# A change to a kernel

A Trainium2 kernel in raw Bass. Each change is traced through the code before it is run; then its result is given, and at the end why.

## The inputs

From the reference program:

~~~python
D_MODEL = 1024
BATCH = 1
SEQ = 256
DEPTH = 2
N_MIXERS = 2
N_CONV_LAYERS = (DEPTH + 1) // 2
N_ATTN_LAYERS = DEPTH // 2
D_FF = 2816
CONV_WIDTH = 31
DIFF_HEAD_DIM = 64
N_DIFF_HEADS = D_MODEL // (2 * DIFF_HEAD_DIM)
Q_BLOCK = 128
EPS = 1e-6
kernel_name = "hybrid_conformer_conv_diff_attn_macaron"
_drawn_inputs = setup_inputs
def setup_inputs(seed: int = 0) -> dict:
    key = jax.random.key(seed)
    ks = jax.random.split(key, 24)
    D, F, W, H, d = D_MODEL, D_FF, CONV_WIDTH, N_DIFF_HEADS, DIFF_HEAD_DIM
    NC, NA = N_CONV_LAYERS, N_ATTN_LAYERS
    nrm = lambda k, shape, s: jax.random.normal(k, shape, jnp.float32) * s
    gain = lambda k, shape: 1.0 + nrm(k, shape, 0.02)
    return {
        "x": nrm(ks[0], (BATCH, SEQ, D), 1.0),
        "ffn_norm": gain(ks[1], (DEPTH, 2, D)),
        "ffn_w_in": nrm(ks[2], (DEPTH, 2, D, 2 * F), D ** -0.5),
        "ffn_w_out": nrm(ks[3], (DEPTH, 2, F, D), F ** -0.5),
        "mix_norm": gain(ks[4], (DEPTH, D)),
        "conv_w_in": nrm(ks[5], (NC, D, 2 * D), D ** -0.5),
        "conv_b_in": nrm(ks[6], (NC, 2 * D), 0.02),
        "conv_dw": nrm(ks[7], (NC, W, D), W ** -0.5),
        "conv_dw_b": nrm(ks[8], (NC, D), 0.02),
        "conv_ln_g": gain(ks[9], (NC, D)),
        "conv_ln_b": nrm(ks[10], (NC, D), 0.02),
        "conv_w_out": nrm(ks[11], (NC, D, D), D ** -0.5),
        "conv_b_out": nrm(ks[12], (NC, D), 0.02),
        "attn_w_qkv": nrm(ks[13], (NA, D, 3 * D), D ** -0.5),
        "attn_q_norm": gain(ks[14], (NA, d)),
        "attn_k_norm": gain(ks[15], (NA, d)),
        "attn_lq1": nrm(ks[16], (NA, d), 0.1),
        "attn_lk1": nrm(ks[17], (NA, d), 0.1),
        "attn_lq2": nrm(ks[18], (NA, d), 0.1),
        "attn_lk2": nrm(ks[19], (NA, d), 0.1),
        "attn_subln_g": gain(ks[20], (NA, 2 * d)),
        "attn_w_out": nrm(ks[21], (NA, D, D), D ** -0.5),
    }
def setup_inputs(seed=0):
    import zlib
    import numpy as np
    out = dict(_drawn_inputs(seed))
    spreads = {}
    factors = {'ffn_norm': 3.373,
     'mix_norm': 2.917,
     'conv_b_in': 3.73,
     'conv_ln_g': 3.484,
     'conv_ln_b': 3.742,
     'attn_q_norm': 7.459,
     'attn_k_norm': 7.827,
     'attn_subln_g': 6.488}
    for name, (base, spread) in spreads.items():
        noise = np.random.default_rng([zlib.crc32(name.encode()), seed]).standard_normal(out[name].shape)
        drawn = base * np.exp(spread * noise) if base else spread * noise
        out[name] = __import__('jax').numpy.asarray(drawn.astype(out[name].dtype))
    for name, factor in factors.items():
        out[name] = (out[name] * factor).astype(out[name].dtype)
    return out
~~~

## The kernel

This version passes the check below. Parts that the changes do not touch are left out, as marked.

~~~python
import math
from contextlib import ExitStack
import numpy as np
import concourse.bass as bass
from concourse import mybir
ALU = mybir.AluOpType
ACT = mybir.ActivationFunctionType
F32 = mybir.dt.float32
F32R = mybir.dt.float32r
AX_X = mybir.AxisListType.X
P = 128
D = 1024
T = 256
TT = T // P
KT = D // P
F = 2816
W = 31
PAD = W - 1
# ... lines 19 to 25 left out
CH = 256
FCH = F // CH
BANK = 512
UNIT = 2048
HALF = UNIT // 2
# ... lines 31 to 43 stand in the diff
UNIT0, CHUNK0, OUT0, FFN0 = [], [], [], []
_u = _c = _o = _f = 0
# ... lines 46 to 55 left out
CONV, ATTN = 1, 4
# ... lines 57 to 59 left out
POWER_AT = {key: n for n, key in enumerate(POWERS)}
GROUP = 4
# ... lines 62 to 70 stand in the diff
        def sem(name):
            return ctx.enter_context(nc.semaphore(name))
# ... lines 73 to 76 left out
        xg = sb("xg", [P, TT, D])
# ... lines 78 to 80 left out
        h_hi = sb("h_hi", [P, 2, 2, T], F32R)
        h_lo = sb("h_lo", [P, 2, 2, T], F32R)
# ... lines 83 to 85 left out
        ident = consts[:, 0:P]
        dist = consts[:, P:3 * P]
        ss = sb("ss", [P, 6, TT, 2])
# ... lines 89 to 95 stand in the diff
        pg = ctx.enter_context(nc.psum_tensor("pg", [P, 2, BANK], F32))
        pt = ctx.enter_context(nc.psum_tensor("pt", [P, 2, BANK], F32))
        at = 0
        ab = mix[:, at:at + TT * BANK].rearrange("p (t n) -> p t n", t=TT)
        at += TT * BANK
# ... lines 101 to 131 stand in the diff
        qT = mix[:, at:at + H * T].rearrange("p (h n) -> p h n", h=H)
        at += H * T
# ... lines 134 to 137 left out
        sc = mix[:, at:at + 2 * 2 * T].rearrange("p (s c n) -> p s c n", s=2, c=2)
        at += 2 * 2 * T
# ... lines 140 to 147 stand in the diff
        lam4 = small[:, 4:4 + 4 * DH].rearrange("p (a d) -> p a d", a=4)
        lsum = small[:, 260:262]
# ... lines 150 to 180 left out
        h_hi_done = sem("h_hi_done")
        h_lo_done = sem("h_lo_done")
# ... lines 183 to 196 stand in the diff
        sig_done = sem("sig_done")
        ab_done = sem("ab_done")
        u_turned = sem("u_turned")
        pad_zero = sem("pad_zero")
        u_placed = sem("u_placed")
        tap_done = sem("tap_done")
        c_turned = sem("c_turned")
        ln_b_set = sem("ln_b_set")
        ln_done = [sem(f"ln_done{t}") for t in range(TT)]
# ... lines 206 to 226 left out
        on_done = sem("on_done")
        on_turned = sem("on_turned")
# ... lines 229 to 244 stand in the diff
                return ffn_w_in[layer, which].rearrange("(k p) n -> p k n", p=P), F
            if kind == "conv":
                return conv_w_in[0].rearrange("(k p) n -> p k n", p=P), D
            return attn_w_qkv[0].rearrange("(k p) n -> p k n", p=P), None
        def w_out_source(s):
            kind, layer, which, _ = STAGES[s]
# ... lines 251 to 253 left out
        def _(sp):
# ... lines 255 to 257 left out
            def load_first(s, n, c, part, i=0):
                slot_free(n, i)
                src, apart = w_in_source(s)
                dst = raw[n % RAW][:].rearrange("p (k n) -> p k n", k=4)
                rows = slice(4 * part, 4 * part + 4)
                for g in range(2):
                    if apart is not None:
                        sp.dma_start(dst[:, :, g * CH:(g + 1) * CH],
                                     src[:, rows, bass.ds(c * CH + g * apart, CH)]).then_inc(raw_ready[n % RAW], 16)
                    else:
                        two = slice(4 * part + 2 * g, 4 * part + 2 * g + 2)
                        sp.dma_start(dst[:, 2 * g:2 * g + 2, :],
                                     src[:, two, bass.ds(QKV_CHUNKS[c] * BANK, BANK)]).then_inc(raw_ready[n % RAW], 16)
            def load_second(s, n, c, i=0):
                slot_free(n, i)
                src = w_out_source(s)
                dst = raw[n % RAW][:].rearrange("p (k n) -> p k n", k=2)
                for g in range(2):
                    sp.dma_start(dst[:, g:g + 1, :], src[:, bass.ds(c * 2 + g, 1), :]).then_inc(raw_ready[n % RAW], 16)
# ... lines 277 to 300 left out
            for half in range(2):
                for t in range(TT):
                    sp.wait_ge(x_ready, 4 * 5 + 2 * half + t + 1)
                    sp.dma_start(out[0, t * P:(t + 1) * P, half * BANK:(half + 1) * BANK],
                                 xs[:, t, half * BANK:(half + 1) * BANK]).then_inc(out_stored, 16)
            sp.wait_ge(out_stored, 16 * 4)
        @block.gpsimd
        def _(pool):
# ... lines 309 to 321 stand in the diff
                src, dst = {"turn": lambda: (msq[:, a, :], rstd[:, a, :]), "ln": lambda: (ln_v, ln_r),
                            "qk": lambda: (grp[:, t, :], grr[:, t, :]), "out": lambda: (grp[:, t, 0:GROUP], grr[:, t, 0:GROUP])}[kind]()
                if kind == "turn" and a == CONV:
                    for half in range(2):
                        pool.wait_ge(turned, 4 * CONV + 2 * half + 2)
# ... lines 327 to 329 left out
                pool.wait_ge(mean_done, n + 1)
                nc.gpsimd.tensor_tensor(dst, src, exponent[:, 0:src.shape[-1]], ALU.pow).then_inc(power_done, 1)
# ... lines 332 to 353 stand in the diff
                        for c in range(2):
                            for b, v in enumerate((attn_q_norm, attn_k_norm)):
                                pool.dma_start(gq[c * DH:(c + 1) * DH, b:b + 1],
                                               v[0].rearrange("(d a) -> d a", a=1)).then_inc(at_loaded, 16)
                        pool.dma_start(gs, attn_subln_g[0].rearrange("(d a) -> d a", a=1)).then_inc(at_loaded, 16)
# ... lines 359 to 361 left out
        def _(pe):
            def unit_ready(n, i=0):
                pe.wait_ge(lo_done, 2 * (n + 1) + i * 2 * RING)
            def products(dst, stat_hi, stat_lo, moves, first, last, begins, ends=None):
# ... lines 366 to 371 left out
                for j, (m_hi, _) in enumerate(moves):
                    mm = pe.matmul(dst[j], stat_lo, m_hi, start=False, stop=last)
                    if ends is not None:
                        mm.then_inc(ends, 1)
            def first_unit(n, part, banks, hooks={}, i=0, norm=None):
                if n:
                    unit_ready(n, i)
                else:
                    pe.wait_ge(lo_done, 1)
                hi, lo = w_hi[n % RING], w_lo[n % RING]
                pieces = [(k, t) for k in range(4) for t in range(TT)]
                if norm is not None:
                    pieces.sort(key=lambda piece: piece[1])
                for j, (k, t) in enumerate(pieces):
                    if j in hooks:
                        hooks[j]()
                    if norm is not None and k == 0:
                        pe.wait_ge(a_lo_done, 4 * norm + 2 * part + t + 1)
                    if n == 0 and j == 2:
                        unit_ready(n)
                    kt = 4 * part + k
                    cols = slice(k * BANK, (k + 1) * BANK)
                    tok = slice(t * P, (t + 1) * P)
                    end = kt == KT - 1
                    products([banks[t]], a_hi[:, kt, tok], a_lo[:, kt, tok], [(hi[:, cols], lo[:, cols])],
                             kt == 0, end, j == 0, chunk_done if end else None)
            def second_unit(s, n, left, first, last, hooks={}, i=0, by_tile=False):
                unit_ready(n, i)
                hi, lo = w_hi[n % RING], w_lo[n % RING]
                def part(k, t, halves, end, begins):
# ... lines 402 to 422 left out
            def turn(r, half, t):
                pe.wait_ge(xg_ready, 4 * r + 2 * half + t + 1)
                if half:
                    pe.wait_ge(a_lo_done, 4 * r + t + 1)
                for k in range(4):
# ... lines 428 to 442 stand in the diff
                banks0 = [acc[:, 2 * t, :] for t in range(TT)]
                def turn_hidden(c, i=0):
# ... lines 445 to 449 left out
                    mm.then_inc(hid_turned, 1)
                def hidden_ready(c, i=0):
# ... lines 452 to 458 stand in the diff
                    n = u + 2 + 3 * (c - 1)
                    first_unit(n, 0, banks, {4: lambda: turn_hidden(c - 1, 0)} if first else {}, i)
# ... lines 461 to 472 left out
            def conv(s):
                u, c0 = UNIT0[s], CHUNK0[s]
                chunks = STAGES[s][3]
# ... lines 476 to 482 stand in the diff
                                              hid[:, t, k * P:(k + 1) * P], ident)
                    mm.then_inc(u_turned, 1)
                for c in range(chunks):
                    banks = [(acc if c % 2 else pg)[:, t, :] for t in range(TT)]
                    if c >= 2:
                        pe.wait_ge(chunk_out, 2 * (c0 + c - 1))
                    if c == 0:
                        enter(s, banks)
# ... lines 491 to 533 stand in the diff
                    second_unit(s, u + 2 * chunks + w, a_left(w), w == 0, w == KT // 2 - 1)
            def attn(s):
# ... lines 536 to 644 left out
        def _(act):
# ... lines 646 to 652 left out
            def tick(n, i=0, mid=None):
                if n + AHEAD < UNITS:
                    round_half(n + AHEAD, 0, i)
                if mid is not None:
                    mid()
                if n + AHEAD < UNITS:
                    round_half(n + AHEAD, 1, i)
            def turn(r, half, t):
                act.wait_ge(turned, 4 * r + 2 * half + t + 1)
                nc.scalar.copy(a_hi[:, 4 * half:4 * half + 4, t * P:(t + 1) * P],
                               pt[:, t, :].rearrange("p (k n) -> p k n", k=4)).then_inc(a_hi_done, 1)
# ... lines 664 to 672 left out
            def enter(s):
                n = UNIT0[s] + AHEAD
                for half in range(2):
                    for t in range(TT):
                        turn(s, half, t)
                    for t in range(TT):
                        square(s, half, t)
                    round_half(n, half)
            def ffn(s):
                f, u, c0 = FFN0[s], UNIT0[s], CHUNK0[s]
                def gate(c, i=0):
                    for t in range(TT):
                        act.wait_ge(chunk_done, 2 * (c0 + c) + t + 1 + i * 4)
                        src = pg[:, t, 0:CH] if c else acc[:, 2 * t, 0:CH]
                        nc.scalar.activation(sil[:, t, :], src, ACT.Silu,
                                             scale=rstd[:, s, t:t + 1]).then_inc(silu_done, 1)
                def hidden(c, i=0):
                    act.wait_ge(hid_turned, FCH * f + c + 1 + i * 2)
                    nc.scalar.copy(h_hi[:, c % 2, :, :].rearrange("p k n -> p (k n)"), pt[:, 0, :]).then_inc(h_hi_done, 1)
# ... lines 692 to 707 left out
                if s:
                    tick(u + 1)
# ... lines 710 to 719 stand in the diff
                    n = u + 2 + 3 * (c - 1)
                    if not skip_first:
# ... lines 722 to 735 left out
            def conv(s):
                u, c0 = UNIT0[s], CHUNK0[s]
# ... lines 738 to 765 stand in the diff
                        tick(u + 2 * c, 0, lambda: place(c - 1))
# ... lines 767 to 788 stand in the diff
                tick(u + 2 * chunks)
                for w in range(1, 4):
                    tick(u + 2 * chunks + w)
            def attn(s):
                u, c0 = UNIT0[s], CHUNK0[s]
                def take(c):
                    for t in range(TT):
                        act.wait_ge(chunk_done, 2 * (c0 + c) + t + 1)
                        src = acc[:, 2 + t, :] if c % 2 else pg[:, t, :]
                        if c not in Q_OR_K:
                            nc.scalar.activation(vv[:, t, (c // 3) * BANK:(c // 3 + 1) * BANK], src, ACT.Copy,
                                                 scale=rstd[:, s, t:t + 1]).then_inc(qkv_out, 1)
                            continue
                        m = Q_OR_K.index(c)
                        if m and t == 0:
                            act.wait_ge(q_turned, TT * m)
                        nc.scalar.activation(xg[:, 0, t * BANK:(t + 1) * BANK], src, ACT.Copy,
                                             scale=rstd[:, s, t:t + 1])
                        nc.scalar.activation(xg[:, 1, t * BANK:(t + 1) * BANK], src, ACT.Square,
                                             scale=rstd[:, s, t:t + 1]).then_inc(qkv_out, 1)
                def place_q(m):
                    dst, a = (qT, 0) if m % 2 == 0 else (kT, 1)
                    if m == 0:
                        act.wait_ge(at_loaded, 16 * 9)
                    for t in range(TT):
                        act.wait_ge(q_turned, 2 * m + t + 1)
                        nc.scalar.activation(dst[:, GROUP * (m // 2):GROUP * (m // 2 + 1), t * P:(t + 1) * P],
                                             pt[:, t, :].rearrange("p (k n) -> p k n", k=4), ACT.Copy,
                                             scale=gq[:, a:a + 1]).then_inc(q_placed, 1)
                def set_bias(h):
                    if h >= 2:
                        act.wait_ge(mx_done, 2 * h - 2)
                    nc.scalar.activation(bias[:, h % 2, :], dist, ACT.Copy, scale=-2.0 ** (-8.0 * (h + 1) / H)).then_inc(bias_set, 1)
# ... lines 822 to 828 left out
                def place_p(n):
# ... lines 830 to 833 left out
                    nc.scalar.copy(aT[:, n % 2, :, :].rearrange("p b n -> p (b n)")[:, 0:keys],
                                   pt[:, 0, 0:keys]).then_inc(p_placed, 1)
# ... lines 836 to 929 left out
        def _(dve):
            links = [0]
            def link(ins):
                links[0] += 1
                ins.then_inc(step, 1)
                dve.wait_ge(step, links[0])
# ... lines 936 to 942 left out
            def tick(n, i=0, mid=None):
                if n + AHEAD < UNITS:
                    rest_half(n + AHEAD, 0, i)
                if mid is not None:
                    mid()
                if n + AHEAD < UNITS:
                    rest_half(n + AHEAD, 1, i)
# ... lines 950 to 972 left out
            def enter(s, scale):
                if s == 0:
                    for half in range(2):
                        for t in range(TT):
                            times_gain(s, half, t)
                    for t in range(TT):
                        turn_rest(s, 0, t)
                    for n in range(3):
                        rest_half(n, 0)
                        rest_half(n, 1)
                    for t in range(TT):
                        turn_rest(s, 1, t)
                    token_factors(s)
                    rest_half(3, 0)
                    rest_half(3, 1)
                    tick(UNIT0[s])
                    return
                n = UNIT0[s] + AHEAD
                for t in range(TT):
                    update(s, 0, t, scale)
                    times_gain(s, 0, t)
                for t in range(TT):
                    update(s, 1, t, scale)
                    turn_rest(s, 0, t)
                    times_gain(s, 1, t)
                rest_half(n, 0)
                for t in range(TT):
                    turn_rest(s, 1, t)
                token_factors(s)
                rest_half(n, 1)
            def ffn(s):
                f, u, c0 = FFN0[s], UNIT0[s], CHUNK0[s]
                def gated(c, i=0):
                    for t in range(TT):
                        dve.wait_ge(silu_done, 2 * (FCH * f + c) + t + 1 + i * 4)
                        src = pg[:, t, CH:2 * CH] if c else acc[:, 2 * t, CH:2 * CH]
                        nc.vector.scalar_tensor_tensor(out=hid[:, t, :], in0=src,
                                                       scalar=rstd[:, s, t:t + 1], in1=sil[:, t, :],
                                                       op0=ALU.mult, op1=ALU.mult).then_inc(chunk_out, 1)
                def hidden(c, i=0):
                    dve.wait_ge(h_hi_done, FCH * f + c + 1 + i * 2)
                    nc.vector.tensor_tensor(h_lo[:, c % 2, :, :].rearrange("p k n -> p (k n)"), pt[:, 0, :],
                                            h_hi[:, c % 2, :, :].rearrange("p k n -> p (k n)").bitcast(F32),
                                            ALU.subtract).then_inc(h_lo_done, 1)
                if s:
                    tick(u + 1)
# ... lines 1019 to 1026 stand in the diff
                    n = u + 2 + 3 * (c - 1)
                    if not skip_first:
# ... lines 1029 to 1042 left out
            def conv(s):
                u, c0 = UNIT0[s], CHUNK0[s]
                chunks = STAGES[s][3]
                def glu(c):
                    src = acc if c % 2 else pg
                    dve.wait_ge(bin_loaded[c * CH // BANK], 16)
                    for t in range(TT):
                        dve.wait_ge(chunk_done, 2 * (c0 + c) + t + 1)
                        nc.vector.scalar_tensor_tensor(
                            out=ab[:, t, :].rearrange("p (g n) -> p g n", g=2),
                            in0=src[:, t, :].rearrange("p (g n) -> p g n", g=2),
                            scalar=rstd[:, s, t:t + 1], in1=b_in[:, :, c * CH:(c + 1) * CH],
                            op0=ALU.mult, op1=ALU.add).then_inc(ab_done, 1)
# ... lines 1056 to 1120 stand in the diff
                    mm = nc.vector.tensor_tensor(xs[:, t, :], xs[:, t, :], b_out, ALU.add)
                link(mm)
                for w in range(1, 4):
                    tick(u + 2 * chunks + w)
            def attn(s):
# ... lines 1126 to 1136 left out
                def norm(scaled, t, n, power, done):
# ... lines 1138 to 1140 left out
                    nc.vector.tensor_tensor(groups(scaled, t, n), groups(scaled, t, n), factors, ALU.mult).then_inc(done, 1)
                def mean_squares(t, n, under):
                    g = grp[:, t, 0:BANK // n]
                    link(nc.vector.reduce_sum(g, groups(halves(1), t, n), AX_X))
                    nc.vector.tensor_scalar(g, g, under / n, under * EPS, ALU.mult, ALU.add).then_inc(mean_done, 1)
# ... lines 1146 to 1239 left out
            for s, (kind, _, _, _) in enumerate(STAGES):
                enter(s, 0.5 if s and STAGES[s - 1][0] == "ffn" else 1.0)
                {"ffn": ffn, "conv": conv, "attn": attn}[kind](s)
# ... lines 1243 to 1255 stand in the diff
        arrays[f"in_{name}"] = a
        args.append(nc.dram_tensor(f"in_{name}", a.shape, mybir.dt.from_np(a.dtype), kind="ExternalInput").ap())
    away = np.arange(P)[:, None] + P - np.arange(2 * P)[None, :]
# ... lines 1259 to 1264 stand in the diff
~~~

## The check

Each version is built for the chip and then run in the instruction-level simulator with its race detector on. The run must end, and the outputs must be finite and agree with the reference within bounds. A version can fail by a data race, a semaphore race, a deadlock, NaN or inf, wrong values, a read of memory that it has not written, or a refusal by the build. The simulator fills memory that was never written with NaN and refuses most reads of bytes that still belong to an earlier tile.

## Change 1, to the kernel above

~~~diff
--- before.py
+++ after.py
@@ -31,13 +31,17 @@
 RAW = 3
 RING = 6
 AHEAD = 4
-MIX = 7600
-VK = 4
-PK = KT - VK
-SLOTS = 3
-DIAGS = 2 * SLOTS
+MIX = 7552
+VK = 3
 ROWS = W + 3
-HEAD, STEP, TAIL = 3, 2 * SLOTS, 4
+PC = 64
+GROUPS = (D - VK * P) // PC
+SHIFTS = 16
+LAG = SHIFTS - 1
+HALVES = 2 * GROUPS
+HALF_COLS = SHIFTS * PC
+DIAG_RING = 4
+BANK_GROUPS = BANK // P
 STAGES = [("ffn", 0, 0, FCH), ("conv", 0, 0, 2 * D // BANK), ("ffn", 0, 1, FCH),
           ("ffn", 1, 0, FCH), ("attn", 1, 0, 3 * D // BANK), ("ffn", 1, 1, FCH)]
 SECOND = {"ffn": FCH, "conv": KT // 2, "attn": KT // 2}
@@ -62,9 +66,11 @@
 QKV_CHUNKS = [0, 2, 4, 1, 3, 5]
 Q_OR_K = [0, 1, 3, 4]
 STEPS = H * TT
-def trunk(nc, x, ffn_norm, ffn_w_in, ffn_w_out, mix_norm, conv_w_in, conv_b_in, conv_dw, conv_dw_b,
-          conv_ln_g, conv_ln_b, conv_w_out, conv_b_out, attn_w_qkv, attn_q_norm, attn_k_norm,
-          attn_lq1, attn_lk1, attn_lq2, attn_lk2, attn_subln_g, attn_w_out, shape_consts, out):
+EARLY = 4
+TAPS_DONE = [VK * W - EARLY - 2, VK * W - EARLY - 1, VK * W]
+def trunk(nc, x, ffn_norm, ffn_w_in, ffn_w_out, mix_norm, conv_w_in, conv_b_in, conv_w_out, conv_b_out,
+          attn_w_qkv, attn_q_norm, attn_k_norm, attn_lq1, attn_lk1, attn_lq2, attn_lk2, attn_subln_g,
+          attn_w_out, shape_consts, conv_table, conv_diags, out):
     with ExitStack() as ctx:
         def sb(name, shape, dt=F32):
             return ctx.enter_context(nc.sbuf_tensor(name, shape, dt))
@@ -89,7 +95,7 @@
         rstd = sb("rstd", [P, 6, TT])
         msq = sb("msq", [P, 6, TT])
         exponent = sb("exponent", [P, 8])
-        more_diags = sb("more_diags", [P, 2, DIAGS - 3, P], F32R)
+        diags = sb("diags", [P, DIAG_RING, HALF_COLS])
         mix = sb("mix", [P, MIX])
         junk = mix[:, 0:2 * BANK].rearrange("p (t n) -> p t n", t=TT)
         acc = ctx.enter_context(nc.psum_tensor("acc", [P, 4, BANK], F32))
@@ -101,31 +107,26 @@
         sg = sil
         up = mix[:, at:at + VK * (PAD + T)].rearrange("p (k n) -> p k n", k=VK)
         at += VK * (PAD + T)
+        up2 = mix[:, at:at + GROUPS * (LAG + P)].rearrange("p (g n) -> p g n", g=GROUPS)
+        at += GROUPS * (LAG + P)
         cv = mix[:, at:at + KT * T].rearrange("p (k n) -> p k n", k=KT)
         at += KT * T
-        rows = cv[:].rearrange("p k n -> p (k n)")[0:ROWS, 0:D]
+        cv2 = cv[:, VK:KT, :].rearrange("p k (h n) -> p (k h) n", h=2)
+        table = mix[:, at:at + KT * ROWS + GROUPS]
         chan = mix[:, at:at + KT * ROWS].rearrange("p (k w) -> p k w", k=KT)
         at += KT * ROWS
-        tap_hi = mix[:, at:at + PK * W].rearrange("p (k w) -> p k w", k=PK).bitcast(F32R)
-        at += PK * W
-        tap_lo = mix[:, at:at + PK * W].rearrange("p (k w) -> p k w", k=PK)
-        at += PK * W
+        group_b = mix[:, at:at + GROUPS]
+        at += GROUPS
         b_out = mix[:, at:at + D]
         at += D
-        bn = mix[:, at:at + 24].rearrange("p (t a s) -> p t a s", t=TT, a=2)
-        at += 24
-        mv = mix[:, at:at + 4].rearrange("p (t a) -> p t a", t=TT)
+        bn = mix[:, at:at + 48].rearrange("p (t a s) -> p t a s", t=2, a=4)
+        at += 48
+        mv = mix[:, at:at + 4].rearrange("p (t a) -> p t a", t=2)
         at += 4
         ln_v, ln_r, ln_b = mix[:, at:at + 2], mix[:, at + 2:at + 4], mix[:, at + 4:at + 5]
         at += 5
         warm = mix[:, at:at + 1]
         at += 1
-        in_h = [h[:].rearrange("p a k n -> p (a k n)") for h in (h_hi, h_lo)]
-        up_hi, up_lo = (h[:, 0:2 * (PAD + T)].rearrange("p (k n) -> p k n", k=2) for h in in_h)
-        def diag(part, d):
-            slot, here = d % DIAGS, 3
-            first = 2 * (PAD + T) + slot * P
-            return in_h[part][:, first:first + P] if slot < here else more_diags[:, part, slot - here, :]
         assert at <= MIX
         b_in = xg
         at = 0
@@ -140,8 +141,8 @@
         aT = hs[:, 0, :, :].rearrange("p t (b n) -> p t b n", n=P)
         bias = hs[:, 1, :, :]
         o_sb = gain[:, 0, :].rearrange("p (t n) -> p t n", t=TT)
-        small = mix[:, at:at + 400]
-        at += 400
+        small = mix[:, at:at + 384]
+        at += 384
         assert at <= MIX
         gq = small[:, 0:2]
         gs = small[:, 2:3]
@@ -183,14 +184,9 @@
         acc_done = sem("acc_done")
         out_stored = sem("out_stored")
         step = sem("step")
-        rows_loaded = sem("rows_loaded")
-        rows_turned = sem("rows_turned")
-        chan_set = sem("chan_set")
-        tap_lo_set = sem("tap_lo_set")
+        table_loaded = sem("table_loaded")
         b_out_loaded = sem("b_out_loaded")
-        up_lo_set = sem("up_lo_set")
-        diag_hi_set = sem("diag_hi_set")
-        diag_lo_set = sem("diag_lo_set")
+        diag_loaded = [sem(f"diag_loaded{i}") for i in range(DIAG_RING)]
         diag_used = sem("diag_used")
         cv_taken = sem("cv_taken")
         bin_loaded = [sem("bin_loaded0"), sem("bin_loaded1")]
@@ -229,16 +225,10 @@
         o_hi_done = sem("o_hi_done")
         o_lo_done = sem("o_lo_done")
         block = ctx.enter_context(nc.Block())
-        def over_taps(engine, pair, do, after_head=None):
-            for j in range(HEAD):
-                do(pair * W + j, j, 0)
-            if after_head is not None:
-                after_head()
-            with engine.Fori(0, (W - HEAD - TAIL) // STEP) as i:
-                for j in range(HEAD, HEAD + STEP):
-                    do(pair * W + j, i * STEP + j, i)
-            for j in range(W - TAIL, W):
-                do(pair * W + j, j, 0)
+        def sums(g):
+            return acc[:, 2 + g // BANK_GROUPS % 2, g % BANK_GROUPS * P:(g % BANK_GROUPS + 1) * P]
+        def by_parity(j):
+            return (pg, pt)[j // 2][:, j % 2, :].rearrange("p (i n) -> p i n", i=2)
         def w_in_source(s):
             kind, layer, which, _ = STAGES[s]
             if kind == "ffn":
@@ -309,13 +299,16 @@
             gains = [ffn_norm[0, 0], mix_norm[0], ffn_norm[0, 1], ffn_norm[1, 0], mix_norm[1], ffn_norm[1, 1]]
             def load_gain(n):
                 pool.dma_start(gain[:, n % 2, :], gains[n].partition_broadcast(P)).then_inc(gain_loaded[n % 2], 16)
+            def load_diags(h):
+                if h >= DIAG_RING:
+                    pool.wait_ge(diag_used, h - DIAG_RING + 1)
+                pool.dma_start(diags[:, h % DIAG_RING, :], conv_diags[h]).then_inc(diag_loaded[h % DIAG_RING], 16)
             pool.wait_ge(x_loaded[TT - 1], 16)
             load_gain(1)
-            pool.dma_start(rows[0:W, :], conv_dw[0]).then_inc(rows_loaded, 16)
-            for a, v in enumerate((conv_dw_b, conv_ln_g, conv_ln_b)):
-                pool.dma_start(rows[W + a:W + a + 1, :], v).then_inc(rows_loaded, 16)
+            pool.dma_start(table, conv_table).then_inc(table_loaded, 16)
             pool.dma_start(b_out, conv_b_out[0].partition_broadcast(P)).then_inc(b_out_loaded, 16)
             nc.gpsimd.memset(up[:, :, 0:PAD], 0.0).then_inc(pad_zero, 1)
+            nc.gpsimd.memset(up2[:, :, 0:LAG], 0.0).then_inc(pad_zero, 1)
             nc.gpsimd.memset(exponent[:, :], -0.5).then_inc(exponent_set, 1)
             pool.wait_ge(exponent_set, 1)
             for n, (kind, a, t) in enumerate(POWERS):
@@ -332,22 +325,12 @@
                 if kind == "turn" and a < 4:
                     pool.wait_ge(xg_ready, 4 * (a + 1))
                     load_gain(a + 2)
+                if kind == "turn" and a == 0:
+                    for h in range(DIAG_RING):
+                        load_diags(h)
                 if kind == "turn" and a == CONV:
-                    pool.wait_ge(tap_lo_set, 1)
-                    def lower(n, j, i):
-                        if n >= SLOTS:
-                            pool.wait_ge(diag_used, n - SLOTS + 1 + i * STEP)
-                        for b in range(2):
-                            mm = nc.gpsimd.tensor_tensor(diag(1, 2 * n + b), ident,
-                                                         tap_lo[:, 2 * (n // W) + b, bass.ds(j, 1)].to_broadcast([P, P]),
-                                                         ALU.mult)
-                        mm.then_inc(diag_lo_set, 1)
-                    pool.wait_ge(acc_done, 4 * CONV)
-                    pool.wait_ge(pad_zero, 1)
-                    for padded in (up_hi, up_lo):
-                        nc.gpsimd.tensor_copy(padded[:, :, 0:PAD], up[:, 0:2, 0:PAD]).then_inc(pad_zero, 1)
-                    for pair in range(PK // 2):
-                        over_taps(pool, pair, lower)
+                    for h in range(DIAG_RING, HALVES):
+                        load_diags(h)
                 if kind == "turn" and a == CONV + 1:
                     pool.wait_ge(x_ready, 4 * (CONV + 1))
                     with nc.allow_non_contiguous_dma(reason="per-feature vectors, once"):
@@ -428,15 +411,10 @@
                     mm = pe.transpose(pt[:, t, k * P:(k + 1) * P],
                                       xg[:, t, half * BANK + k * P:half * BANK + (k + 1) * P], ident)
                 mm.then_inc(turned, 1)
-            def enter(s, banks, extra=None):
+            def enter(s, banks):
                 turn(s, 0, 1)
                 first_unit(UNIT0[s], 0, banks, {5: lambda: turn(s, 1, 0), 6: lambda: turn(s, 1, 1)}, norm=s)
-                first_unit(UNIT0[s] + 1, 1, banks, {0: extra} if extra is not None else {}, norm=s)
-            def turn_rows():
-                pe.wait_ge(rows_loaded, 16 * 4)
-                for k in range(KT):
-                    mm = pe.transpose(acc[:, 3, k * ROWS:(k + 1) * ROWS], rows[:, k * P:(k + 1) * P], ident[0:ROWS, 0:ROWS])
-                mm.then_inc(rows_turned, 1)
+                first_unit(UNIT0[s] + 1, 1, banks, norm=s)
             def ffn(s):
                 f, u, o0 = FFN0[s], UNIT0[s], OUT0[s]
                 banks = [pg[:, t, :] for t in range(TT)]
@@ -452,7 +430,7 @@
                     pe.wait_ge(h_lo_done, FCH * f + c + 1 + i * 2)
                 def left(slot):
                     return lambda k: (h_hi[:, slot, k, :], h_lo[:, slot, k, :])
-                enter(s, banks0, turn_rows if s == 0 else None)
+                enter(s, banks0)
                 def chunk(c, b, i, first):
                     if c > 1:
                         pe.wait_ge(chunk_out, 2 * (o0 + c) + i * 4)
@@ -476,7 +454,7 @@
                 def turn_u(c):
                     pe.wait_ge(chunk_out, 2 * (c0 + c + 1))
                     if c >= 2:
-                        pe.wait_ge(u_placed, c - 1)
+                        pe.wait_ge(u_placed, 2 * c - 2)
                     for k in range(2):
                         for t in range(TT):
                             mm = pe.transpose(pt[:, c % 2, (2 * k + t) * P:(2 * k + t + 1) * P],
@@ -491,43 +469,58 @@
                     else:
                         first_unit(u + 2 * c, 0, banks, {4: lambda: turn_u(c - 1)})
                         first_unit(u + 2 * c + 1, 1, banks)
-                for pair in range(PK // 2):
-                    first = chunks - PK // 2 + pair
-                    if pair:
-                        pe.wait_ge(u_placed, first + 1)
-                    pe.wait_ge(up_lo_set, pair + 1)
-                    pe.wait_ge(pad_zero, 3)
-                    def shifted(n, j, i):
-                        pe.wait_ge(diag_hi_set, n + 1 + i * STEP)
-                        pe.wait_ge(diag_lo_set, n + 1 + i * STEP)
-                        begins, ends = n % W == 0, n % W == W - 1
-                        for b in range(2):
-                            dst = acc[:, 2 - 2 * pair + b, 0:T]
-                            d_hi, d_lo = diag(0, 2 * n + b), diag(1, 2 * n + b)
-                            u_hi, u_lo = up_hi[:, b, bass.ds(j, T)], up_lo[:, b, bass.ds(j, T)]
-                            pe.matmul(dst, d_hi, u_hi, start=begins, stop=False)
-                            pe.matmul(dst, d_hi, u_lo, start=False, stop=False)
-                            mm = pe.matmul(dst, d_lo, u_hi, start=False, stop=ends)
+                def taps(g):
+                    pe.wait_ge(u_placed, VK + g // 2 + 1)
+                    if g >= 2 * BANK_GROUPS:
+                        pe.wait_ge(cv_taken, g - 2 * BANK_GROUPS + 1)
+                    for h in (2 * g, 2 * g + 1):
+                        pe.wait_ge(diag_loaded[h % DIAG_RING], 16 * (h // DIAG_RING + 1))
+                        for i in range(SHIFTS // 2):
+                            b = h % 2 * (SHIFTS // 2) + i
+                            mm = pe.matmul(sums(g), diags[:, h % DIAG_RING, i * P:(i + 1) * P],
+                                           up2[:, g, LAG - b:LAG - b + P], start=b == 0, stop=b == SHIFTS - 1)
                         mm.then_inc(diag_used, 1)
-                    over_taps(pe, pair, shifted, (lambda: turn_u(chunks - 1)) if pair == 0 else None)
-                for k0, k1 in ((4, 6), (0, 4), (6, 8)):
-                    for t, banks in enumerate((pg, pt)):
-                        for k in range(k0, k1):
-                            a = k // 4
-                            if t == 0 and k % 2 == 0:
-                                if k < VK:
-                                    pe.wait_ge(tap_done, W * (k + 2))
-                                else:
-                                    pe.wait_ge(cv_taken, k - VK + 2)
-                            mm = pe.transpose(banks[:, a, (k % 4) * P:(k % 4 + 1) * P], cv[:, k, t * P:(t + 1) * P], ident)
-                        if k0 != 4:
-                            mm.then_inc(c_turned, 1)
+                def turn_group(g):
+                    pe.wait_ge(cv_taken, g + 1)
+                    k, half = VK + g // 2, g % 2
+                    at = k % 2 * P + half * PC
+                    return pe.transpose(by_parity(k // 2)[:, :, at:at + PC], cv2[:, g, :], ident)
+                def turn_tile(k):
+                    pe.wait_ge(tap_done, TAPS_DONE[k])
+                    for i in range(2):
+                        mm = pe.transpose(by_parity(k // 2)[:, i, k % 2 * P:(k % 2 + 1) * P],
+                                          cv[:, k, :].rearrange("p (m i) -> p i m", i=2)[:, i, :], ident)
+                    return mm
+                pe.wait_ge(pad_zero, 2)
+                taps(0)
+                taps(1)
+                turn_u(chunks - 1)
+                for g in range(2, 6):
+                    taps(g)
+                pe.wait_ge(u_placed, KT)
+                taps(6)
+                for g in (2, 3):
+                    turn_group(g)
+                taps(7)
+                turn_group(4)
+                turn_group(5).then_inc(c_turned, 1)
+                taps(8)
+                turn_group(6)
+                taps(9)
+                turn_group(7)
+                for g in (0, 1):
+                    turn_group(g)
+                turn_tile(0)
+                turn_tile(1).then_inc(c_turned, 1)
+                turn_tile(2).then_inc(c_turned, 1)
+                turn_group(8)
+                turn_group(9).then_inc(c_turned, 1)
                 for j in range(KT // 2):
-                    for t in range(TT):
-                        pe.wait_ge(ln_done[t], j // 2 + 1)
+                    for i in range(2):
+                        pe.wait_ge(ln_done[i], j // 2 + 1)
                         for k in range(2):
-                            mm = pe.transpose((pt if j % 2 else pg)[:, j // 2, k * T + t * P:k * T + (t + 1) * P],
-                                              xg[:, t, (2 * j + k) * P:(2 * j + k + 1) * P], ident)
+                            mm = pe.transpose((pg, pt)[j // 2][:, j % 2, k * T + i * P:k * T + (i + 1) * P],
+                                              xg[:, i, (2 * j + k) * P:(2 * j + k + 1) * P], ident)
                     mm.then_inc(n_turned, 1)
                 for w in range(KT // 2):
                     pe.wait_ge(s_lo_done, w + 1)
@@ -710,10 +703,6 @@
                 act.wait_ge(power_done, POWER_AT["turn", s, 0] + 1)
                 gate(0)
                 if s == 0:
-                    act.wait_ge(rows_turned, 1)
-                    nc.scalar.copy(chan[:].rearrange("p k w -> p (k w)"), acc[:, 3, 0:KT * ROWS]).then_inc(chan_set, 1)
-                    act.wait_ge(chan_set, 1)
-                    nc.scalar.copy(tap_hi, chan[:, VK:KT, 0:W]).then_inc(chan_set, 1)
                     tick(u + 1)
                 tick(u + 2, 0, lambda: hidden(0))
                 def chunk(c, i, skip_first):
@@ -738,28 +727,24 @@
                 chunks = STAGES[s][3]
                 def place(c):
                     act.wait_ge(u_turned, c + 1)
-                    dst = up[:, 2 * c:2 * c + 2, :] if 2 * c < VK else up_hi
-                    if 2 * c > VK:
-                        act.wait_ge(diag_used, W * (c - VK // 2))
-                    nc.scalar.copy(dst[:, :, PAD:PAD + T],
-                                   pt[:, c % 2, :].rearrange("p (k n) -> p k n", k=2)).then_inc(u_placed, 1)
+                    for k in (2 * c, 2 * c + 1):
+                        src = pt[:, c % 2, k % 2 * T:(k % 2 + 1) * T]
+                        if k < VK:
+                            mm = nc.scalar.copy(up[:, k, PAD:PAD + T], src)
+                        else:
+                            for half in range(2):
+                                for i in range(2):
+                                    mm = nc.scalar.copy(up2[i * PC:(i + 1) * PC, 2 * (k - VK) + half, LAG:LAG + P],
+                                                        src[half * PC:(half + 1) * PC, :].rearrange("p (m i) -> p i m", i=2)[:, i, :])
+                        mm.then_inc(u_placed, 1)
                 def sigmoids(c):
                     for t in range(TT):
                         act.wait_ge(ab_done, 2 * c + t + 1)
                         nc.scalar.activation(sg[:, t, :], ab[:, t, CH:2 * CH], ACT.Sigmoid).then_inc(sig_done, 1)
-                def upper(n, j, i):
-                    if n >= SLOTS:
-                        act.wait_ge(diag_used, n - SLOTS + 1 + i * STEP)
-                    for b in range(2):
-                        mm = nc.scalar.activation(diag(0, 2 * n + b), ident, ACT.Copy,
-                                                  scale=tap_hi[:, 2 * (n // W) + b, bass.ds(j, 1)].bitcast(F32))
-                    mm.then_inc(diag_hi_set, 1)
-                def take(pair):
-                    act.wait_ge(diag_used, W * (pair + 1))
-                    for b in range(2):
-                        k = VK + 2 * pair + b
-                        nc.scalar.activation(cv[:, k, :], acc[:, 2 - 2 * pair + b, 0:T], ACT.Identity,
-                                             bias=chan[:, k, W:W + 1]).then_inc(cv_taken, 1)
+                def take(g):
+                    act.wait_ge(diag_used, 2 * (g + 1))
+                    nc.scalar.activation(cv2[:, g, :], sums(g), ACT.Identity, bias=group_b[:, g:g + 1]).then_inc(cv_taken, 1)
+                act.wait_ge(table_loaded, 16)
                 enter(s)
                 for c in range(chunks):
                     if c:
@@ -767,22 +752,24 @@
                     tick(u + 2 * c + 1)
                     if c < chunks - 1:
                         sigmoids(c)
-                over_taps(act, 0, upper, lambda: sigmoids(chunks - 1))
+                sigmoids(chunks - 1)
                 place(chunks - 1)
-                over_taps(act, 1, upper, lambda: take(0))
-                take(1)
+                for g in range(GROUPS):
+                    take(g)
                 nc.scalar.activation(warm, chan[:, 0, 0:1], ACT.Silu)
                 act.wait_ge(power_done, POWER_AT["ln", 0, 0] + 1)
                 act.wait_ge(ln_b_set, 1)
                 for a in range(2):
-                    nc.scalar.activation(xg[:, 1, a * BANK:(a + 1) * BANK], pt[:, a, :], ACT.Identity,
+                    nc.scalar.activation(xg[:, 1, a * BANK:(a + 1) * BANK].rearrange("p (b n) -> p b n", b=2),
+                                         (pg, pt)[a][:, :, T:2 * T], ACT.Identity,
                                          bias=ln_b, scale=ln_r[:, 1:2]).then_inc(ln_done[1], 1)
                 for j in range(KT // 2):
                     act.wait_ge(n_turned, j + 1)
                     for k in range(2):
                         kt = 2 * j + k
-                        mm = nc.scalar.activation(cv[:, kt, :], (pt if j % 2 else pg)[:, j // 2, k * T:(k + 1) * T], ACT.Silu,
-                                                  bias=chan[:, kt, W + 2:W + 3], scale=chan[:, kt, W + 1:W + 2])
+                        mm = nc.scalar.activation(cv[:, kt, :].rearrange("p (m i) -> p i m", i=2),
+                                                  (pg, pt)[j // 2][:, j % 2, k * T:(k + 1) * T].rearrange("p (i m) -> p i m", i=2),
+                                                  ACT.Silu, bias=chan[:, kt, W + 2:W + 3], scale=chan[:, kt, W + 1:W + 2])
                     mm.then_inc(act_done, 1)
                     act.wait_ge(act_done, j + 1)
                     nc.scalar.copy(a_hi[:, 2 * j:2 * j + 2, :], cv[:, 2 * j:2 * j + 2, :]).then_inc(s_hi_done, 1)
@@ -1019,8 +1006,6 @@
                 power_ready("turn", s, 0)
                 gated(0)
                 if s == 0:
-                    dve.wait_ge(chan_set, 2)
-                    nc.vector.tensor_tensor(tap_lo, chan[:, VK:KT, 0:W], tap_hi.bitcast(F32), ALU.subtract).then_inc(tap_lo_set, 1)
                     tick(u + 1)
                 tick(u + 2, 0, lambda: hidden(0))
                 def chunk(c, i, skip_first):
@@ -1056,65 +1041,67 @@
                     for t in range(TT):
                         dve.wait_ge(sig_done, 2 * c + t + 1)
                         nc.vector.tensor_tensor(hid[:, t, :], ab[:, t, 0:CH], sg[:, t, :], ALU.mult).then_inc(chunk_out, 1)
-                def first_tap(c):
-                    dve.wait_ge(u_placed, c + 1)
-                    for k in (2 * c, 2 * c + 1):
-                        nc.vector.tensor_scalar(cv[:, k, :], up[:, k, 0:T], chan[:, k, 0:1], chan[:, k, W:W + 1],
-                                                ALU.mult, ALU.add).then_inc(tap_done, 1)
-                def more_taps(c, start, stop, step):
-                    with dve.Fori(0, (stop - start) // step) as i:
-                        for j in range(start, start + step):
-                            for b, k in enumerate((2 * c, 2 * c + 1)):
-                                dve.wait_ge(tap_done, 2 * (W * c + j - 1) + b + 1 + i * 2 * step)
-                                nc.vector.scalar_tensor_tensor(
-                                    out=cv[:, k, :], in0=up[:, k, bass.ds(i * step + j, T)],
-                                    scalar=chan[:, k, bass.ds(i * step + j, 1)], in1=cv[:, k, :],
-                                    op0=ALU.mult, op1=ALU.add).then_inc(tap_done, 1)
-                def lower_input(c):
-                    dve.wait_ge(u_placed, c + 1)
-                    nc.vector.tensor_tensor(up_lo[:, :, PAD:PAD + T], pt[:, c % 2, :].rearrange("p (k n) -> p k n", k=2),
-                                            up_hi[:, :, PAD:PAD + T].bitcast(F32), ALU.subtract).then_inc(up_lo_set, 1)
-                dve.wait_ge(pad_zero, 1)
+                def tap(k, j):
+                    if j == 0:
+                        dve.wait_ge(u_placed, k + 1)
+                        mm = nc.vector.tensor_scalar(cv[:, k, :], up[:, k, 0:T], chan[:, k, 0:1], chan[:, k, W:W + 1],
+                                                     ALU.mult, ALU.add)
+                    else:
+                        dve.wait_ge(tap_done, tapped[k])
+                        mm = nc.vector.scalar_tensor_tensor(out=cv[:, k, :], in0=up[:, k, j:j + T], scalar=chan[:, k, j:j + 1],
+                                                            in1=cv[:, k, :], op0=ALU.mult, op1=ALU.add)
+                    mm.then_inc(tap_done, 1)
+                    tapped[VK] += 1
+                    tapped[k] = tapped[VK]
+                tapped = [0] * (VK + 1)
+                dve.wait_ge(pad_zero, 2)
+                dve.wait_ge(table_loaded, 16)
                 power_ready("turn", s, 0)
                 tick(u + 1)
                 glu(0)
                 tick(u + 2)
                 tick(u + 3)
                 glu(1)
-                first_tap(0)
-                more_taps(0, 1, 5, 2)
+                for j in range(0, EARLY):
+                    tap(0, j)
+                    tap(1, j)
                 tick(u + 4)
+                glu(2)
+                for j in range(EARLY, 2 * EARLY):
+                    tap(0, j)
+                    tap(1, j)
+                    tap(2, j - EARLY)
                 tick(u + 5)
-                glu(2)
-                more_taps(0, 5, 9, 2)
-                tick(u + 6)
-                lower_input(2)
-                tick(u + 7)
                 glu(3)
-                more_taps(0, 9, W - 2, 5)
-                more_taps(0, W - 2, W, 1)
-                first_tap(1)
-                more_taps(1, 1, 3, 1)
-                lower_input(3)
-                more_taps(1, 3, W, 7)
-                for a in range(2):
-                    for t, banks in enumerate((pg, pt)):
-                        dve.wait_ge(c_turned, 2 * a + t + 1)
-                        mm = nc.vector.bn_stats(bn[:, t, a, :], banks[:, a, :])
-                        if a == 1:
-                            link(mm)
-                            link(nc.vector.bn_aggr(mv[:, t, :], bn[:, t, :, :]))
+                for j in range(2 * EARLY, W):
+                    tap(0, j)
+                    tap(1, j)
+                    tap(2, j - EARLY)
+                for j in range(W - EARLY, W):
+                    tap(2, j)
+                assert tapped[:VK] == TAPS_DONE
+                for n, j in enumerate((2, 0, 1, 3)):
+                    dve.wait_ge(c_turned, n + 1)
+                    for i in range(2):
+                        mm = nc.vector.bn_stats(bn[:, i, j, :], by_parity(j)[:, i, :])
+                link(mm)
+                for i in range(2):
+                    mm = nc.vector.bn_aggr(mv[:, i, :], bn[:, i, :, :])
+                link(mm)
                 nc.vector.tensor_scalar(ln_v, mv[:, :, 1], EPS, None, ALU.add).then_inc(mean_done, 1)
                 power_ready("ln", 0, 0)
                 nc.vector.scalar_tensor_tensor(out=ln_b, in0=mv[:, 1, 0:1], scalar=-1.0, in1=ln_r[:, 1:2],
                                                op0=ALU.mult, op1=ALU.mult).then_inc(ln_b_set, 1)
                 for a in range(2):
-                    nc.vector.tensor_scalar(xg[:, 0, a * BANK:(a + 1) * BANK], pg[:, a, :],
-                                            mv[:, 0, 0:1], ln_r[:, 0:1], ALU.subtract, ALU.mult).then_inc(ln_done[0], 1)
+                    nc.vector.tensor_scalar(xg[:, 0, a * BANK:(a + 1) * BANK].rearrange("p (b n) -> p b n", b=2),
+                                            (pg, pt)[a][:, :, 0:T], mv[:, 0, 0:1], ln_r[:, 0:1],
+                                            ALU.subtract, ALU.mult).then_inc(ln_done[0], 1)
                 for j in range(KT // 2):
                     dve.wait_ge(s_hi_done, j + 1)
                     nc.vector.tensor_tensor(a_lo[:, 2 * j:2 * j + 2, :], cv[:, 2 * j:2 * j + 2, :],
                                             a_hi[:, 2 * j:2 * j + 2, :].bitcast(F32), ALU.subtract).then_inc(s_lo_done, 1)
+                tick(u + 6)
+                tick(u + 7)
                 dve.wait_ge(b_out_loaded, 16)
                 tick(u + 2 * chunks)
                 for t in range(TT):
@@ -1243,13 +1230,26 @@
             for half in range(2):
                 for t in range(TT):
                     update(len(STAGES), half, t, 0.5)
-NAMES = ["x", "ffn_norm", "ffn_w_in", "ffn_w_out", "mix_norm", "conv_w_in", "conv_b_in", "conv_dw", "conv_dw_b",
-         "conv_ln_g", "conv_ln_b", "conv_w_out", "conv_b_out", "attn_w_qkv", "attn_q_norm", "attn_k_norm",
-         "attn_lq1", "attn_lk1", "attn_lq2", "attn_lk2", "attn_subln_g", "attn_w_out"]
+NAMES = ["x", "ffn_norm", "ffn_w_in", "ffn_w_out", "mix_norm", "conv_w_in", "conv_b_in", "conv_w_out", "conv_b_out",
+         "attn_w_qkv", "attn_q_norm", "attn_k_norm", "attn_lq1", "attn_lk1", "attn_lq2", "attn_lk2", "attn_subln_g",
+         "attn_w_out"]
+def conv_layouts(dw, dw_b, ln_g, ln_b):
+    per = np.concatenate([dw, dw_b[None], ln_g[None], ln_b[None]], axis=0)
+    per = per.T.reshape(KT, P, ROWS).transpose(1, 0, 2).reshape(P, KT * ROWS)
+    late = dw_b[VK * P:].reshape(GROUPS, PC).T
+    table = np.concatenate([per, np.concatenate([late, late], axis=0)], axis=1)
+    taps = dw[::-1, VK * P:].reshape(W, GROUPS, PC)
+    spread = np.zeros((GROUPS, 2, PC, 2 * SHIFTS, PC), np.float32)
+    c = np.arange(PC)
+    for q in range(W):
+        spread[:, 0, c, q, c] = taps[q]
+        spread[:, 1, c, q + 1, c] = taps[q]
+    spread = spread.reshape(GROUPS, P, 2, HALF_COLS).transpose(0, 2, 1, 3).reshape(HALVES, P, HALF_COLS)
+    return np.ascontiguousarray(table), np.ascontiguousarray(spread)
 def kernel(**inputs):
     import concourse.bacc as bacc
     from concourse.bass_utils import run_bass_kernel_spmd as run
-    nc = bacc.Bacc("TRN2", target_bir_lowering=False, num_devices=1)
+    nc = bacc.Bacc("TRN2", target_bir_lowering=False, num_devices=1, dynamic_dma_scratch_size=4096)
     arrays, args = {}, []
     for name in NAMES:
         a = np.ascontiguousarray(inputs[name])
@@ -1259,6 +1259,10 @@
     consts = np.concatenate([np.eye(P), np.where(away < 0, FAR, away)], axis=1).astype(np.float32)
     arrays["in_consts"] = consts
     args.append(nc.dram_tensor("in_consts", consts.shape, F32, kind="ExternalInput").ap())
+    table, spread = conv_layouts(*(np.asarray(inputs[n])[0] for n in ("conv_dw", "conv_dw_b", "conv_ln_g", "conv_ln_b")))
+    for name, a in (("in_conv_table", table), ("in_conv_diags", spread)):
+        arrays[name] = a
+        args.append(nc.dram_tensor(name, a.shape, mybir.dt.from_np(a.dtype), kind="ExternalInput").ap())
     y = nc.dram_tensor("out_y", (1, T, D), F32, kind="ExternalOutput").ap()
     trunk(nc, *args, y)
     return run(nc, [arrays], core_ids=[0]).results[0]["out_y"]
~~~

### Trace

1. Hunks in order.
   - Constants: MIX 7552, VK 3, GROUPS = (1024-384)/64 = 10, HALVES 20, BANK_GROUPS 4.
   - EARLY and TAPS_DONE = [87, 88, 93]; `trunk` takes a table and diagonals.
   - `more_diags` gives way to `diags` [128, 4, 1024].
   - `mix` layout: `up` (3 tiles), new `up2`, `cv2`, `table`, `group_b`, larger `bn`; `small` 384.
   - Semaphores: `table_loaded`, `diag_loaded[4]`; the rows, chan, tap_lo and diag_hi/lo ones go.
   - Helpers `sums` (acc banks 2, 3) and `by_parity` (pg, pt banks).
   - Pool loads the diagonals by DMA.
   - PE: `turn_rows` gone; `taps`, `turn_group`, `turn_tile`; a new bank rule for the transposes after the layer norm.
   - ACT: `place`, `take`, the norm and Silu views.
   - DVE: unrolled `tap`, `bn_stats` by parity, the norm, two later ticks.
   - Host: `conv_layouts`, smaller DMA scratch.

2. Space in `mix`, conv side: 1024 + 858 + 1430 + 2048 + 272 + 10 + 1024 + 48 + 4 + 5 + 1 = 6724, below 7552, if the left-out lines before `sg` advance `at` no further. For attention, `small` falls by 16 and MIX by 48; the other allocations are partly left out, so that sum stays open.

3. Does SBUF still fit? `diags` takes 16384 bytes per partition, `more_diags` gave back 3072, `mix` 192: growth 13120. `dynamic_dma_scratch_size=4096` against the 16 KiB carveout that the Trainium skill's SBUF page states frees 12288, if the argument counts bytes per partition. Net growth is 832 bytes. Several allocations are left out, so the full total cannot be formed; nothing printed shows an overflow.

4. Diagonal ring. `load_diags(h)` waits `diag_used` >= h-3 for h >= 4, and each slot has its own semaphore. PE waits `16 * (h // DIAG_RING + 1)`: h=0 gives 16, h=4 gives 32 on slot 0, h=19 gives 80 on slot 3. The load for h=4 starts only after PE used h=0, which waited for the first 16. No two loads share a count in flight. `mm.then_inc(diag_used, 1)` sits on the last of 8 matmuls, which complete in order. Closed.

5. Tap arithmetic. For group g, partitions 0..63 hold even tokens and 64..127 odd ones, at column 15+m. Shift b reads columns 15-b to 142-b, inside the 143 wide row. `spread` puts tap q at block q for even input and q+1 for odd, total 32 blocks of 64, hence 16 stationaries of 128 columns, 8 per half. Column block 2b serves output parity 0 and 2b+1 parity 1. An even-token output at m reads even input m-b with q=2b, and odd input m-b with q=2b-1, whose offset is 2b-1 tokens. Both agree with reversed taps. Closed.

6. `place` increments `u_placed` once per tile k. `turn_u(2)` waits 2, both tiles of chunk 0; `turn_u(3)` waits 4. `taps(0)` and `taps(1)` need 4, which `place(1)` gives before `place(3)`. `place(3)` needs `turn_u(3)`, which PE issues after `taps(1)`. `taps(8)` waits `cv_taken` 1, and ACT reaches `take(0)` after `place(3)`. No cycle.

7. TAPS_DONE: the paired loops end with tap(0,30), tap(1,30), tap(2,26), then four more of tile 2. Total 93, so tile 0 ends at 93-4-2 = 87 and tile 1 at 88. The assert holds.

8. Are PE and ACT in one bank in `taps`/`take`? `sums(0)` to `sums(3)` all lie in acc bank 2. `take(0)` waits `diag_used` 2 and follows `place(3)`, thus `turn_u(3)`; PE is then free to run `taps(2)` into bank 2, as only g >= 8 waits for `cv_taken`. The bytes are disjoint, but the PSUM page of the Trainium skill gives a collision for any two engines in one bank and quadrant. That is one conflict of kind B.

9. Statistics. Groups 2..5 fill pt bank 0 (k = 4, 5), tiles 0, 1 pg bank 0, groups 0, 1 and tile 2 pg bank 1, groups 6..9 pt bank 1. The `c_turned` order is j = 2, 0, 1, 3, matching DVE's `(2, 0, 1, 3)`. pt is free after `u_placed` KT. Closed.

10. Normalisation. DVE sets `ln_b_set`, then for a=0 reads `(pg, pt)[a][:, :, 0:T]`, columns 0..255 of both pg banks, and increments `ln_done[0]`. ACT, after `ln_b_set`, reads `(pg, pt)[a][:, :, T:2 * T]`, columns 256..511 of the same two banks, and increments `ln_done[1]`. The two run side by side, with nothing between them.

11. Who may overwrite those columns? PE, j=0, i=0: `pe.wait_ge(ln_done[i], j // 2 + 1)` waits `ln_done[0]` >= 1 only. It then writes `(pg, pt)[j // 2][:, j % 2, k * T + i * P:...]`: k=0 gives pg bank 0 columns 0..127, k=1 gives columns 256..383. Columns 256..383 are half of ACT's a=0 input. `ln_done[1]` is waited for only at i=1, after both i=0 writes.

12. Is there another order? PE's previous waits, `tap_done` and `cv_taken`, all precede the ACT read. `xg[:, 0]`, the source, comes from DVE alone. In the version before, DVE read whole pg banks and ACT whole pt banks, and j=0 with t=0 wrote pg bank 0, which `ln_done[0]` covered; the split by column broke that pairing. So PE's write and ACT's read of pg[:, 0, 256:384] are unordered.

13. Other trips. j=1 is covered, since j=0 i=1 has waited `ln_done[1]` >= 1. j=2, i=0 waits `ln_done[0]` >= 2 and writes pt bank 0 columns 256..383, while ACT's a=1 read needs `ln_done[1]` 2: the same fault. j=3 is covered.

14. The moved `tick(u + 6)` and `tick(u + 7)` serve units u+10 and u+11, needed at w=2 and 3, whose PE waits come after `s_lo_done`. Closed.

15. Weighing. The overlap of bytes in step 11 is present on every schedule as a missing order, whichever engine finishes first, and step 8 adds a bank conflict earlier in program order. Both are races over PSUM. The forecast is that the race detector reports a data race.

Verdict before the run: it fails with a data race (chance of passing: 6 in 100).

### Result

The version failed with a data race.

~~~text
PsumBankConflict: PSUM bank conflict (core 0): Activation READ(acc) and the earlier PE WRITE(acc) both use PSUM bank 2, partitions 0-31, and nothing orders them: the earlier instruction is PE instruction #1118 and engine Activation is only synchronized with PE instructions through #1108.
Prior Instruction I-1580 :  PE Matmult out=[dt.float32@acc_set+1280:[[2048, 128], [1, 128]]] in=[dt.float32@mix_set+2174:[[7552, 128], [1, 128]], dt.float32@diags_set+1152:[[4096, 128], [1, 128]]] start_tensor_calc=False stop_tensor_calc=False tile_size=(128, 128) tile_position=(0, 0) 
Current Instruction I-4287 : ACT Activation wait:S[diag_used]>=2 out=[dt.float32@mix_set+4080:[[7552, 128], [1, 128]]] in=[dt.float32@acc_set+1024:[[2048, 128], [1, 128]], dt.float32@mix_set+5632:[[7552, 128], [1, 1]], 1, 0] func=ActivationFunctionType.Identity  update:S[cv_taken]++1
~~~

## Trying a fix

Step 8 found it: I-4287 is `take(0)` reading acc+1024; I-1580 is `taps(2)` writing acc+1280, both bank 2. Each group needs the other bank, reused only after its take. Steps 10 to 13 hold the sibling: DVE and ACT share pg, pt banks, and PE waits too little.

~~~diff
--- before.py
+++ after.py
@@ -42,5 +42,5 @@
 HALF_COLS = SHIFTS * PC
 DIAG_RING = 4
-BANK_GROUPS = BANK // P
+BANK_GROUPS = 1
 STAGES = [("ffn", 0, 0, FCH), ("conv", 0, 0, 2 * D // BANK), ("ffn", 0, 1, FCH),
           ("ffn", 1, 0, FCH), ("attn", 1, 0, 3 * D // BANK), ("ffn", 1, 1, FCH)]
@@ -517,6 +517,7 @@
                 turn_group(9).then_inc(c_turned, 1)
                 for j in range(KT // 2):
+                    pe.wait_ge(ln_done[0], j // 2 + 1)
+                    pe.wait_ge(ln_done[1], 2)
                     for i in range(2):
-                        pe.wait_ge(ln_done[i], j // 2 + 1)
                         for k in range(2):
                             mm = pe.transpose((pg, pt)[j // 2][:, j % 2, k * T + i * P:k * T + (i + 1) * P],
@@ -760,5 +761,7 @@
                 act.wait_ge(power_done, POWER_AT["ln", 0, 0] + 1)
                 act.wait_ge(ln_b_set, 1)
-                for a in range(2):
+                for a in (1, 0):
+                    if a == 0:
+                        act.wait_ge(ln_done[0], 1)
                     nc.scalar.activation(xg[:, 1, a * BANK:(a + 1) * BANK].rearrange("p (b n) -> p b n", b=2),
                                          (pg, pt)[a][:, :, T:2 * T], ACT.Identity,
@@ -1094,4 +1097,6 @@
                                                op0=ALU.mult, op1=ALU.mult).then_inc(ln_b_set, 1)
                 for a in range(2):
+                    if a:
+                        dve.wait_ge(ln_done[1], 1)
                     nc.vector.tensor_scalar(xg[:, 0, a * BANK:(a + 1) * BANK].rearrange("p (b n) -> p b n", b=2),
                                             (pg, pt)[a][:, :, 0:T], mv[:, 0, 0:1], ln_r[:, 0:1],
~~~

With `BANK_GROUPS` 1, groups alternate acc banks 2 and 3, and `taps(g)` waits `cv_taken` g-1, so PE and `take` never share one. `taps(2)` needs `take(0)`, behind `turn_u(3)`, already issued: no cycle. DVE takes pg while ACT takes pt, then they swap; PE waits for both readers. The main risk is another bank conflict or a wrong value in the conv stage past `take(0)`, unreached so far. Chance of passing: 80 in 100.

The patched version passed the check.

The pass bears out the bank order of `taps` and `take`; the patched version was not run on a chip. The patch cures the fault. It gives up four groups side by side in a bank: PE starts `taps(g)` only after `take(g - 2)`. DVE and ACT each wait for the other's first read before the second. The normalisation waits rest on the code, as no run tested them alone.

## Why change 1 failed

Two engines may not touch one PSUM bank and quadrant at once, even in disjoint columns. The Trainium skill's PSUM page says that a TensorE write meeting a ScalarE read raises `PSUM_COLLISION` and mostly corrupts the read, so the fault is real on a chip whenever the accesses coincide. Before the change each sum had a bank of its own, `acc[:, 2 - 2 * pair + b, 0:T]`, so `take(0)` drained banks 2 and 3 while the second pair filled banks 0 and 1.

The normalisation needs two rules. Two readers on different engines conflict as well when they are in one bank and quadrant at once, and a bank may be rewritten only after every engine that reads it. Before the change DVE read whole `pg` banks and ACT whole `pt` banks, so one semaphore covered each.

The trace in hindsight. The forecast was right, and step 8 decided it. One count is false: step 11 calls columns 256 to 383 of `pg` bank 0 half of ACT's a=0 input, but that input spans columns 256 to 511 of both `pg` banks, so they are a quarter of it; the missing order stands all the same.

Steps 2 and 3 leaned on left-out lines. The message's offsets 4080 (3312 + 768) and 5632 confirm the conv layout of step 2 up to `group_b`, and reaching the simulator shows that the space fits.

Steps 10 to 13 name a second fault, which stands in the failing code though its run stopped earlier. They follow PE's write; step 10 sets the two reads side by side in the same banks but does not name that as a conflict, which it is. The patched version orders both: DVE and ACT swap `pg` and `pt`, and PE waits for both semaphores before it writes.

To carry over. When a change packs several matmul groups into one PSUM bank that another engine drains group by group, check that each other group's write to that bank and quadrant is ordered before or after the drain, since disjoint columns still conflict.
